# A change to a kernel

A Trainium2 kernel in Tile for eight cores. Each change is traced through the code before it is run; then its result is given, and at the end why.

## The inputs

From the reference program:

~~~python
D_MODEL = 1024
BATCH = 1
SEQ = 256
DEPTH = 1
HEAD_DIM = 64
ROT_DIM = HEAD_DIM // 4
ROPE_THETA = 500000.0
N_HEADS_A = 8
MOBA_BLOCK = 256
MOBA_TOPK = 3
MOBA_CHUNK = 64
DIL_PAIRS = ((128, 1), (512, 4), (2048, 16))
HEADS_PER_GROUP_B = 4
N_HEADS_B = HEADS_PER_GROUP_B * len(DIL_PAIRS)
WIDTH_A = N_HEADS_A * HEAD_DIM
WIDTH_B = N_HEADS_B * HEAD_DIM
WIDTH_B_OUT = HEADS_PER_GROUP_B * HEAD_DIM
IN_COLS = 3 * WIDTH_A + 3 * WIDTH_B + 2 * D_MODEL
N_EXPERTS = 32
TOP_K = 4
D_FF = D_MODEL
SWIGLU_LIMIT = 7.0
SWIGLU_ALPHA = 1.702
EXPERT_BLOCK = 128
NORM_EPS = 1e-5
kernel_name = "moba_dilated_gated_moe_hybrid"
_drawn_inputs = setup_float32
def setup_float32(seed: int = 0) -> dict:
    key = jax.random.key(0)
    ks = jax.random.split(key, 20)
    f32 = jnp.float32
    nrm = lambda k, shape, s: jax.random.normal(k, shape, f32) * s
    L, D, E, F = DEPTH, D_MODEL, N_EXPERTS, D_FF
    return {
        "x": nrm(ks[0], (BATCH, SEQ, D), 1.0),
        "ln_mix_g": 1.0 + nrm(ks[1], (L, D), 0.02),
        "w_in": nrm(ks[2], (L, D, IN_COLS), D ** -0.5),
        "b_gate_a": nrm(ks[3], (L, D), 0.02),
        "b_gate_b": nrm(ks[4], (L, D), 0.02),
        "w_o_a": nrm(ks[5], (L, WIDTH_A, D), WIDTH_A ** -0.5),
        "w_o_b": nrm(ks[6], (L, WIDTH_B_OUT, D), WIDTH_B_OUT ** -0.5),
        "w_out": nrm(ks[7], (L, D, D), D ** -0.5),
        "ln_ffn_g": 1.0 + nrm(ks[8], (L, D), 0.02),
        "w_router": nrm(ks[9], (L, D, E), D ** -0.5),
        "b_router": nrm(ks[10], (L, E), 0.01),
        "w_gate": nrm(ks[11], (L, E, D, F), D ** -0.5),
        "b_gate": nrm(ks[12], (L, E, F), 0.01),
        "w_up": nrm(ks[13], (L, E, D, F), D ** -0.5),
        "b_up": nrm(ks[14], (L, E, F), 0.01),
        "w_down": nrm(ks[15], (L, E, F, D), F ** -0.5),
        "b_down": nrm(ks[16], (L, E, D), 0.01),
        "ln_final_g": 1.0 + nrm(ks[17], (D,), 0.02),
    }
def setup_float32(seed=0):
    import zlib
    import numpy as np
    out = dict(_drawn_inputs(seed))
    spreads = {}
    factors = {'b_gate_a': 8.0,
     'b_gate_b': 21.472,
     'b_gate': 23.994,
     'b_up': 34.946,
     'b_down': 22.798,
     'ln_final_g': 23.799,
     'ln_mix_g': 2.675,
     'b_router': 3.093}
    for name, (base, spread) in spreads.items():
        noise = np.random.default_rng([zlib.crc32(name.encode()), seed]).standard_normal(out[name].shape)
        drawn = base * np.exp(spread * noise) if base else spread * noise
        out[name] = __import__('jax').numpy.asarray(drawn.astype(out[name].dtype))
    for name, factor in factors.items():
        out[name] = (out[name] * factor).astype(out[name].dtype)
    return out
def setup_inputs():
    return {k: jnp.asarray(v).astype(jnp.bfloat16) for k, v in setup_float32(0).items()}
~~~

## The kernel

This version passes the check below. Parts that the changes do not touch are left out, as marked.

~~~python
import numpy as np
import ml_dtypes
from concourse import mybir
import concourse.bass as bass
SH = ("core_a", "core_b", "hbm")
PAIR = ("core_a", "core_b")
ALL = [list(range(8))]
F32 = mybir.dt.float32
F16 = mybir.dt.float16
BF = mybir.dt.bfloat16
I32 = mybir.dt.int32
ALU = mybir.AluOpType
ACTF = mybir.ActivationFunctionType
AX = mybir.AxisListType
EPS = 1e-5
NEG = -1e30
NSLOT = 17
def input_shard_spec():
    return {
        "b_gate_a": (None, PAIR),
        "b_gate_b": (None, PAIR),
        "w_o_a": (None, None, PAIR),
        "w_o_b": (None, None, PAIR),
        "w_out": (None, PAIR, None),
        "w_gate": (None, SH, None, None),
        "b_gate": (None, SH, None),
        "w_up": (None, SH, None, None),
        "b_up": (None, SH, None),
        "w_down": (None, SH, None, None),
        "b_down": (None, SH, None),
    }
def _rope_table():
    inv = 500000.0 ** (-np.arange(8, dtype=np.float64) / 8)
    ang = np.arange(256)[None, :] * inv[:, None]
    C = np.ones((64, 256))
    S = np.zeros((64, 256))
    for j in range(8):
        C[j] = C[j + 8] = np.cos(ang[j])
        S[j] = -np.sin(ang[j])
        S[j + 8] = np.sin(ang[j])
    return np.concatenate([C, S], 1).astype(np.float16)
def kernel(tc, ins, outs):
# ... lines 43 to 46 left out
    with tc.sbuf_pool(name="wts", bufs=1) as wp, tc.sbuf_pool(name="sb", bufs=1) as sb, \
            tc.sbuf_pool(name="wk", bufs=2) as wk, tc.psum_pool(name="ps", bufs=8) as pp:
        def ps(shape, dt=F32):
            full = pp.tile([128, 512 if dt == F32 else 1024], dt, name="ps", tag="ps")
            n = int(np.prod(shape[1:]))
            v = full[0:shape[0], 0:n]
            if len(shape) == 3:
                v = v.rearrange("p (a b) -> p a b", a=shape[1])
            return v
        def slot(name, dt=BF):
            return wp.tile([128, 4096], dt, name=name, tag="w", bufs=NSLOT)
        def v2(ap, a):
            return ap.rearrange("p (a b) -> p a b", a=a)
        slA = slot("slA")
        slB = slot("slB", F16)
        winq = v2(slot("winq")[:], 8)
        wing = v2(slot("wing")[:, 0:2048], 8)
        send = slot("send", F16)[0:64].rearrange("p (h d u t) -> p h d u t", h=4, d=2, u=2)
        recv = slot("recv", F16)[0:64].rearrange("p (r u t) -> p r u t", r=8, u=2)
        slR = slot("slR", F16)[0:64].rearrange("p (u t) -> p u t", u=16)
        slG = slot("slG")
        slP = slot("slP", F16)
        slH = slot("slH")
        slO = slot("slO", F16)
        o_all = v2(slO[0:64, 0:3072], 8)
        slP6 = v2(slO[0:64, 0:1536], 6)
        x_sb = v2(slA[:, 0:2048], 2)
        sp.dma_start(out=x_sb, in_=ins["x"][0].rearrange("(t p) d -> p t d", p=128))
        vec = sb.tile([16, 128], BF, name="vec")
        vecg = sb.tile([4, 128], BF, name="vecg")
        warm = sb.tile([128, 1], F32, name="warm")
        dve.memset(warm[:], 0.0)
        act.dma_start(out=vec[0:8, :], in_=ins["ln_mix_g"][0].rearrange("(k p) -> k p", p=128))
        act.activation(out=warm[:], in_=warm[:], func=ACTF.Exp)
        act.dma_start(out=vec[8:16, :], in_=ins["ln_ffn_g"][0].rearrange("(k p) -> k p", p=128))
# ... lines 82 to 85 left out
        for hf in range(2):
# ... lines 87 to 91 left out
        rope = sb.tile([64, 512], F16, name="rope")
        sp.dma_start(out=rope[:], in_=rope_d[:, :])
        woa = v2(slH[0:64, 0:2048], 8)
        wob = v2(slH[0:64, 2048:3072], 4)
        sp.dma_start(out=woa, in_=ins["w_o_a"][0].rearrange("(h p) c -> p h c", p=64))
        sp.dma_start(out=wob, in_=ins["w_o_b"][0].rearrange("(h p) c -> p h c", p=64))
        wout = v2(sb.tile([128, 2048], BF, name="wout", tag="xT")[:], 2)
        sp.dma_start(out=wout, in_=ins["w_out"][0].rearrange("(i p) c -> p i c", p=128))
        xsh = sb.tile([128, 256], BF, name="xsh")
        for t in range(2):
            sp.dma_start(out=xsh[t * 64:(t + 1) * 64, :],
                         in_=ins["x"][0].rearrange("(n a) (c f) -> n (a c) f", a=16, c=4)
                         [bass.ds(pid + t * 8, 1)].rearrange("n q f -> q (n f)"))
        half = sb.tile([128, 2], F32, name="halfc")
        dve.memset(half[:], -0.5)
        onesf = sb.tile([128, 512], F16, name="onesf")
        dve.memset(onesf[:], 1.0)
        ones = onesf[:, 0:128]
        cst = sb.tile([128, 960], F16, name="cst")
# ... lines 111 to 115 left out
        identb = sb.tile([128, 128], BF, name="identb")
# ... lines 117 to 120 left out
        perm = sb.tile([64, 64], F16, name="perm")
# ... lines 122 to 129 left out
        def late_constants():
            pool.affine_select(out=maskA, in_=v2(zer, 2), pattern=[[128, 2], [-1, 256]], compare_op=ALU.is_ge, fill=NEG,
                               base=0, channel_multiplier=1)
            di = sb.tile([128, 256], I32, name="di", tag="G")
            dm = sb.tile([128, 256], I32, name="dm", tag="Cw")
# ... lines 135 to 153 left out
            pool.affine_select(out=s8, in_=s8, pattern=[[-1, 512]], compare_op=ALU.is_ge, fill=0.0, base=63,
                               channel_multiplier=64)
        def late_loads():
            pool.dma_start(out=wr[:], in_=ins["w_router"][0].rearrange("(k p) e -> p k e", p=128))
            pool.dma_start(out=br[:], in_=ins["b_router"][0:1, :].partition_broadcast(128).rearrange("p o e -> p (o e)")
                           if len(ins["b_router"][0:1, :].partition_broadcast(128).shape) == 3
                           else ins["b_router"][0:1, :].partition_broadcast(128))
            pool.dma_start(out=gf4[:], in_=ins["ln_final_g"][:].rearrange("(h c f) -> c h f", h=2, c=4))
            pool.dma_start(out=bgu[0:8, 0:4, :], in_=ins["b_gate"][0].rearrange("e (k p) -> k e p", p=128))
            pool.dma_start(out=bgu[0:8, 4:8, :], in_=ins["b_up"][0].rearrange("e (k p) -> k e p", p=128))
            pool.dma_start(out=bd[0:4, :], in_=ins["b_down"][0])
        wr = sb.tile([128, 8, 32], BF, name="wr")
        br = sb.tile([128, 32], BF, name="br")
        gf4 = sb.tile([4, 2, 128], BF, name="gf4")
        bgu = sb.tile([128, 8, 128], BF, name="bgu")
        bd = sb.tile([4, 1024], BF, name="bd")
        ss = sb.tile([128, 2], F32, name="ss")
        j0 = wk.tile([128, 1024], F16, name="junk", bufs=1)
        act.activation(out=j0[:], in_=x_sb[:, 0, :], func=ACTF.Square, accum_out=ss[:, 0:1])
        j1 = wk.tile([128, 1024], F16, name="junk2", bufs=1)
        dve.scalar_tensor_tensor(j1[:], x_sb[:, 1, :], 1.0, x_sb[:, 1, :], ALU.mult, ALU.mult, accum_out=ss[:, 1:2])
        ms = sb.tile([128, 2], F32, name="ms")
        dve.tensor_scalar(ms[:], ss[:], 1.0 / 1024, EPS, ALU.mult, ALU.add)
        rstd = sb.tile([128, 2], F32, name="rstd")
        pool.tensor_tensor(rstd[:], ms[:], half[:], ALU.pow)
        late_constants()
        late_loads()
        vps = ps([128, 16], BF)
        pe.transpose(vps, vec[0:16, :], identb[0:16, 0:16])
        vt = sb.tile([128, 20], F32, name="vt")
        dve.tensor_copy(vt[:, 0:16], vps)
        for t in range(2):
            dve.tensor_scalar(xs[:, t, :], x_sb[:, t, :], rstd[:, t:t + 1], None, ALU.mult)
        def transpose_all(src, dst, scale):
            for q in range(2):
                tp = ps([128, 1024], F16)
                for k in range(4):
                    for t in range(2):
                        pe.transpose(tp[:, k * 256 + t * 128:k * 256 + (t + 1) * 128], src(t, q * 4 + k), ident)
                for k in range(4):
                    kk = q * 4 + k
                    if scale is None:
                        if k % 2 == 0:
                            (act.copy if q else dve.tensor_copy)(dst[:, kk:kk + 2, :].rearrange("p a b -> p (a b)"),
                                                                tp[:, k * 256:(k + 2) * 256])
                    elif kk % 2 == 0:
                        dve.tensor_scalar(dst[:, kk, :], tp[:, k * 256:(k + 1) * 256], scale[:, kk:kk + 1], None, ALU.mult)
                    else:
                        act.activation(out=dst[:, kk, :], in_=tp[:, k * 256:(k + 1) * 256], func=ACTF.Copy,
                                       scale=scale[:, kk:kk + 1])
        transpose_all(lambda t, k: xs[:, t, k * 128:(k + 1) * 128], hT, vt[:, 0:8])
        pidv = dve.partition_id()
        par = pidv % 2
        for h in range(4):
            p_ = ps([64, 2, 256])
            for u in range(2):
                for k in range(8):
                    pe.matmul(p_[:, u, :], winq[:, k, u * 256 + h * 64:u * 256 + (h + 1) * 64], hT[:, k, :],
                              start=(k == 0), stop=(k == 7))
            act.copy(send[:, h, 0], p_)
            dve.tensor_copy(send[:, h, 1], p_)
        with tc.collective(replica_groups=ALL, shared_outs=[recv], sems=1) as cc:
            (sem,) = cc.sems
            n = cc.remote_dma_broadcast_einops(recv.rearrange("p r u t -> p r (u t)"),
                                               send.rearrange("p h d u t -> p (h d u t)"), remote_sem=sem,
                                               rearrange="R p (S f) -> S p R f")
            cc.wait_inc(sem, n, acquire=[recv])
        order = []
        for pr in range(2):
            for e in (2 * pr, 2 * pr + 1):
                for hf in range(2):
                    order += [("w_gate", e, hf), ("w_up", e, hf)]
            for hf in range(2):
                order += [("w_down", 2 * pr, hf), ("w_down", 2 * pr + 1, hf)]
        W = {}
        stream = []
        def pull(dst, src):
            d = sp.dma_start(out=dst, in_=src)
            if len(stream) >= 2:
                tc.add_manual_dep(d.ins, stream[-2].ins.name,
                                  mybir.DependencyInfo(mybir.DependencyClass.Sync, mybir.DependencyReason.DATA),
                                  reason="throttle")
            stream.append(d)
        def load_weights(n0, n1):
            for n, (nm, e, hf) in list(enumerate(order))[n0:n1]:
                wsrc = ins[nm][0, e].rearrange("(k p) f -> p k f", p=128)[:, :, hf * 512:(hf + 1) * 512]
                if n < len(order) - 1:
                    w = v2(slot("w")[:], 8)
                    pull(w, wsrc)
                    W[nm, e, hf] = [w[:, k, :] for k in range(8)]
                else:
                    W[nm, e, hf] = []
                    for q in range(2):
                        w = v2(slot("w")[:, 0:2048], 4)
                        pull(w, wsrc[:, q * 4:(q + 1) * 4, :])
                        W[nm, e, hf] += [w[:, k, :] for k in range(4)]
        load_weights(0, NSLOT - 11)
        fi = sb.tile([128, 16], F32, name="fi")
        dve.memset(fi[:], 0.0)
        dve.memset(fi[:, 0:1], 1.0)
        dve.memset(fi[:, 9:10], 1.0)
        flag = sb.tile([128, 3], F32, name="flag")
        dve.tensor_copy(flag[:, 0:1], fi[:, bass.ds(pidv, 1)])
        dve.tensor_copy(flag[:, 1:2], fi[:, bass.ds(par, 1)])
        dve.tensor_copy(flag[:, 2:3], fi[:, bass.ds(par + 8, 1)])
# ... lines 259 to 261 left out
        hbg = sb.tile([128, 4], F32, name="hbg")
        dve.tensor_scalar(hbg[:], gvp, 0.5, None, ALU.mult)
        hb2 = sb.tile([128, 2], F32, name="hb2")
# ... lines 265 to 269 left out
        tg = sb.tile([128, 2, 256], F32, name="tg")
# ... lines 271 to 274 left out
        wrg = sb.tile([128, 8, 32], F16, name="wrg")
        for k in range(8):
            pool.tensor_scalar(wrg[:, k, :], wr[:, k, :], vt[:, 8 + k:9 + k], None, ALU.mult)
        quad = sb.tile([128, 128], F32, name="quad")
        pool.affine_select(out=quad[:].rearrange("p (a b) -> p a b", b=4), in_=ones.rearrange("p (a b) -> p a b", b=4),
                           pattern=[[-4, 32], [0, 4]], compare_op=ALU.is_ge, fill=0.0, base=0, channel_multiplier=1)
        pool.affine_select(out=quad[:].rearrange("p (a b) -> p a b", b=4), in_=quad[:].rearrange("p (a b) -> p a b", b=4),
                           pattern=[[4, 32], [0, 4]], compare_op=ALU.is_ge, fill=0.0, base=3, channel_multiplier=-1)
        rep4 = sb.tile([4, 128], BF, name="rep4")
        dve.tensor_copy(rep4[:].rearrange("p (a b) -> p a b", b=4), ident[0:4, None, 0:4].broadcast_to([4, 32, 4]))
        qkA = slR[:, 0:2, :]
        dve.tensor_copy(qkA, recv[:, 0:2, bass.ds(par, 1), :].rearrange("p r u t -> p r (u t)"))
        vA = slR[:, 2, :]
        dve.tensor_copy(vA, recv[:, 2, bass.ds(par, 1), :].rearrange("p u t -> p (u t)"))
        flat = recv.rearrange("p r u t -> p (r u) t")
        C2 = rope[:, None, 0:256].broadcast_to([64, 2, 256])
        S2 = rope[:, None, 256:512].broadcast_to([64, 2, 256])
        def rope_of(raw, dst, t1, t2, sel=None):
            sw = ps([64, 2, 256])
            pe.matmul(sw, perm[:], raw, start=True, stop=True)
            dve.tensor_tensor(t1, raw, C2, ALU.mult)
            dve.tensor_tensor(t2, sw, S2, ALU.mult)
        qkr = sb.tile([64, 2, 256], F16, name="qkr")
        t1 = slR[:, 3:5, :]
        t2 = slR[:, 5:7, :]
        rope_of(qkA, qkr[:], t1, t2)
        dve.tensor_tensor(qkr[:], t1, t2, ALU.add)
        s1 = slR[:, 8:14, :]
        s2 = slP6
        for j in range(3):
            rope_of(flat[:, 6 + 2 * j:8 + 2 * j, :], s1[:, 2 * j:2 * j + 2, :], s1[:, 2 * j:2 * j + 2, :],
                    s2[:, 2 * j:2 * j + 2, :])
        qB = sb.tile([64, 3, 128], F16, name="qB")
        kB = sb.tile([64, 3, 256], F16, name="kB")
        dve.tensor_tensor(kB[:], s1[:, 3:6, :], s2[:, 3:6, :], ALU.add)
        dve.tensor_tensor(qB[:], s1[:, 0:3, bass.ds(par * 128, 128)], s2[:, 0:3, bass.ds(par * 128, 128)], ALU.add)
        dve.tensor_copy(maskB.rearrange("p (h x) -> p h x", h=1),
                        slG[:, 512:2048].rearrange("p (h x) -> p h x", h=2)[:, bass.ds(par, 1), :])
        sA = ps([128, 2, 256])
        pe.matmul(sA, identb[:], maskA, start=True, stop=False)
        for t in range(2):
            pe.matmul(sA[:, t, :], qkr[:, 0, t * 128:(t + 1) * 128], qkr[:, 1, :], start=False, stop=(t == 1))
        vtp = pp.tile([128, 1024], F16, name="ps", tag="ps")
        vv = vtp[:, 0:512].rearrange("p (t u d) -> p t u d", t=2, u=4)
# ... lines 319 to 322 left out
        V = sb.tile([128, 2, 4, 64], F16, name="V")
# ... lines 324 to 331 left out
        nm = sb.tile([128, 5], F32, name="nm")
        lsum = sb.tile([128, 4], F32, name="lsum")
        P = v2(slP[:, 0:1280], 5)
# ... lines 335 to 337 left out
        nb = sb.tile([128, 3], F32, name="nb")
# ... lines 339 to 345 left out
        nbx = sb.tile([128, 1], F32, name="nbx")
        dve.tensor_reduce(nbx[:], nm[:, 2:5], AX.X, ALU.max)
        dve.tensor_scalar(nb[:, 2:3], nbx[:], -0.125, None, ALU.mult)
        act.activation(out=P[:, 2:4, :], in_=sB0, func=ACTF.Exp, scale=0.125, bias=nb[:, 2:3], accum_out=lsum[:, 2:3])
        act.activation(out=P[:, 4, :], in_=sB1, func=ACTF.Exp, scale=0.125, bias=nb[:, 2:3], accum_out=lsum[:, 3:4])
        lr = sb.tile([128, 3], F32, name="lr")
        lB = sb.tile([128, 1], F32, name="lB")
        dve.reciprocal(lr[:, 0:2], lsum[:, 0:2])
        for t in range(2):
            dve.tensor_scalar(Pn[:, t, :], P[:, t, :], lr[:, t:t + 1], None, ALU.mult)
        tpA = ps([128, 2, 256], F16)
        for kt in range(2):
            for t in range(2):
# ... lines 359 to 368 left out
        oT = ps([64, 384])
        for kt in range(2):
            pe.matmul(oT[:, 0:256], V[:, kt, 0, :], PTa[:, kt, :], start=(kt == 0), stop=(kt == 1))
        for g in range(3):
            for kt in range(2):
                pe.matmul(oT[:, 256:384], V[:, kt, 1 + g, :], PTb[:, g * 2 + kt, :],
                          start=(g == 0 and kt == 0), stop=(g == 2 and kt == 1))
        o_my = sb.tile([64, 384], F16, name="o_my")
        act.copy(o_my[:], oT)
        with tc.collective(replica_groups=ALL, shared_outs=[o_all], sems=1) as cc:
            (sem,) = cc.sems
            n = cc.remote_dma_broadcast_einops(o_all, o_my[:], remote_sem=sem, repeat="R p f -> S p R f")
            cc.wait_inc(sem, n, acquire=[o_all])
        load_weights(NSLOT - 11, len(order))
        mp = ps([128, 2, 256])
        for i in range(2):
            cs = slice(i * 128, (i + 1) * 128)
            for c in range(8):
                pe.matmul(mp[:, i, :], woa[:, (c % 2) * 4 + c // 2, cs], o_all[:, c, 0:256], start=(c == 0), stop=False)
            for h in range(4):
                pe.matmul(mp[:, i, :], wob[:, h, cs], o_all[:, 2 * h:2 * h + 2, 256:384], start=False, stop=(h == 3))
        mixT = sb.tile([128, 2, 256], F16, name="mixT")
        dve.scalar_tensor_tensor(mixT[:], tg[:], 1.0, mp, ALU.add, ALU.mult)
        yx = sb.tile([128, 2, 1024], F16, name="yx", tag="A")
        rx = sb.tile([128, 8, 256], F16, name="rx", tag="B")
        for t in range(2):
            for hf in range(2):
                p_ = ps([128, 512])
                for i in range(2):
                    pe.matmul(p_, mixT[:, i, t * 128:(t + 1) * 128], wout[:, i, hf * 512:(hf + 1) * 512],
                              start=(i == 0), stop=(i == 1))
                if hf == 0:
                    act.activation(out=yx[:, t, 0:512], in_=p_, func=ACTF.Copy, scale=0.5)
                else:
                    dve.tensor_scalar(yx[:, t, 512:1024], p_, 0.5, None, ALU.mult)
        with tc.collective(replica_groups=ALL, shared_outs=[rx[:]], sems=1) as cc:
            (sem,) = cc.sems
            n = 0
            for t in range(2):
                n += cc.remote_dma_broadcast_einops(rx[t * 64:(t + 1) * 64], yx[:, t, :], remote_sem=sem,
                                                    rearrange="R (S a) (c f) -> S (a c) R f", sizes={"c": 4})
            cc.wait_inc(sem, n, acquire=[rx[:]])
        xps = ps([128, 256])
        pe.matmul(xps, identb[:], xsh[:], start=True, stop=False)
        for r in range(8):
            pe.matmul(xps, ident, rx[:, r, :], start=False, stop=(r == 7))
        x2m = sb.tile([128, 256], F16, name="x2m")
        act.copy(x2m[:], xps)
        x2 = sb.tile([128, 2, 1024], F16, name="x2")
        with tc.collective(replica_groups=ALL, shared_outs=[x2[:]], sems=1) as cc:
            (sem,) = cc.sems
            n = 0
            for t in range(2):
                n += cc.remote_dma_broadcast_einops(x2[:, t, :], x2m[t * 64:(t + 1) * 64, :], remote_sem=sem,
                                                    repeat="R (a c) f -> S (R a) (c f)", sizes={"c": 4})
            cc.wait_inc(sem, n, acquire=[x2[:]])
        x2T = sb.tile([128, 8, 256], F16, name="x2T", tag="xT")
        transpose_all(lambda t, k: x2[:, t, k * 128:(k + 1) * 128], x2T, None)
        ss2 = sb.tile([128, 2], F32, name="ss2")
        j2 = wk.tile([128, 1024], F16, name="junk", bufs=1)
        act.activation(out=j2[:], in_=x2[:, 0], func=ACTF.Square, accum_out=ss2[:, 0:1])
        j3 = wk.tile([128, 1024], F16, name="junk2", bufs=1)
        dve.scalar_tensor_tensor(j3[:], x2[:, 1], 1.0, x2[:, 1], ALU.mult, ALU.mult, accum_out=ss2[:, 1:2])
        ms2 = sb.tile([128, 2], F32, name="ms2")
        dve.tensor_scalar(ms2[:], ss2[:], 1.0 / 1024, EPS, ALU.mult, ALU.add)
        rstd2 = sb.tile([128, 2], F32, name="rstd2")
        pool.tensor_tensor(rstd2[:], ms2[:], half[:], ALU.pow)
        lp = ps([128, 2, 32])
        for t in range(2):
            for k in range(8):
                pe.matmul(lp[:, t, :], x2T[:, k, t * 128:(t + 1) * 128], wrg[:, k, :], start=(k == 0), stop=(k == 7))
        lg = sb.tile([128, 2, 32], F32, name="lg")
        top = sb.tile([128, 2, 8], F32, name="top")
        ntop = sb.tile([128, 2], F32, name="ntop")
        ex = sb.tile([128, 2, 32], F32, name="ex")
        msk = sb.tile([128, 2, 32], F16, name="msk")
        pm = sb.tile([128, 2, 32], F32, name="pm")
        lse = sb.tile([128, 2], F32, name="lse")
        rl = sb.tile([128, 2], F32, name="rl")
# ... lines 448 to 456 left out
        ml = sb.tile([128, 2, 4], F16, name="ml")
        dve.tensor_copy(ml[:], msk[:, :, bass.ds(pidv * 4, 4)])
        rp = ps([128, 2, 4])
        pe.matmul(rp[:, 0, :], upper, ml[:, 0, :], start=True, stop=True)
        pe.matmul(rp[:, 1, :], ones, ml[:, 0, :], start=True, stop=False)
        pe.matmul(rp[:, 1, :], upper, ml[:, 1, :], start=False, stop=True)
        big = sb.tile([128, 2, 4], F32, name="big")
        dve.tensor_scalar(big[:], ml[:], -10000.0, 10000.0, ALU.mult, ALU.add)
        rk = sb.tile([128, 2, 4], F32, name="rk")
        dve.tensor_tensor(rk[:], big[:], rp, ALU.add)
        O = sb.tile([128, 8, 64], F16, name="O")
        G = sb.tile([128, 2, 256], F16, name="G", tag="G")
        Cw = sb.tile([128, 8, 64], F16, name="Cw", tag="Cw")
        dve.tensor_tensor(O[:], iota[:, None, :].broadcast_to([128, 8, 64]),
# ... lines 471 to 474 left out
        xg = sb.tile([128, 8, 256], F16, name="xg")
# ... lines 476 to 483 left out
        aT = [None] * 4
        ysb = [None] * 2
        def gate_up(e):
            pgu = []
            for wi, nm_ in enumerate(("w_gate", "w_up")):
                p_ = ps([128, 512])
                pe.matmul(p_, bgu[0:8, wi * 4 + e, :], sel8[0:8, :], start=True, stop=False)
                pgu.append(p_)
            for hf in range(2):
                for wi, nm_ in enumerate(("w_gate", "w_up")):
                    for fb in range(4):
                        f = hf * 4 + fb
                        for k in range(8):
                            pe.matmul(pgu[wi][:, f * 64:(f + 1) * 64], W[nm_, e, hf][k][:, fb * 128:(fb + 1) * 128],
                                      xg[:, k, e * 64:(e + 1) * 64], start=False, stop=(f == 7 and k == 7))
            gh = mo[:, 0, :]
            dve.tensor_scalar(gh, pgu[0], 7.0, 0.5, ALU.min, ALU.mult)
            th = mo[:, 1, :]
            act.activation(out=th, in_=gh, func=ACTF.Tanh, scale=1.702)
            u = mo[:, 2, :]
            dve.tensor_scalar(u, pgu[1], 7.0, -7.0, ALU.min, ALU.max)
            sg = mo[:, 3, :]
            dve.scalar_tensor_tensor(sg, th, 1.0, gh, ALU.add, ALU.mult)
            a = wk.tile([128, 512], F16, name="a", bufs=4)
            dve.scalar_tensor_tensor(a[:], u, 1.0, sg, ALU.add, ALU.mult)
            aT[e] = a
        def down(pr, hf, y):
            p_ = ps([128, 512])
            for j in range(2):
                e = 2 * pr + j
                for k in range(8):
                    pe.matmul(p_[j * 64:(j + 1) * 64, :], aT[e][:, k * 64:(k + 1) * 64], W["w_down", e, hf][k],
                              start=(k == 0), stop=(k == 7))
            o = hf * 512
            act.copy(y[:, o:o + 256], p_[:, 0:256])
            dve.tensor_copy(y[:, o + 256:o + 512], p_[:, 256:512])
        mo = sb.tile([128, 4, 512], F32, name="mo")
        gate_up(0)
        for t in range(2):
            dve.scalar_tensor_tensor(pm[:, t, :], lg[:, t, :], top[:, t, 3:4], ex[:, t, :], ALU.is_ge, ALU.mult,
                                     accum_out=lse[:, t:t + 1])
        dve.reciprocal(rl[:], lse[:])
        pl = sb.tile([128, 2, 4], F32, name="pl")
# ... lines 527 to 530 left out
        for pr in range(2):
# ... lines 532 to 534 left out
        CT = sb.tile([128, 4, 128], F16, name="CT")
        act.copy(CT[:], cp)
        plh = sb.tile([128, 2, 4], F16, name="plh")
        dve.tensor_copy(plh[:], pl[:])
        pT = sb.tile([4, 2, 128], F16, name="pT")
# ... lines 540 to 544 left out
        ysb = [wk.tile([128, 1024], F16, name="y", bufs=2) for _ in range(2)]
        for hf in range(2):
# ... lines 547 to 550 left out
        for hf in range(2):
            for t in range(2):
# ... lines 553 to 555 left out
                pe.matmul(p_, pT[:, t, :], bd[:, cs], start=False, stop=False)
                pe.matmul(p_, CT[:, t, :], ysb[0][:, cs], start=False, stop=False)
                yp[t, hf] = p_
        gfp = ps([128, 256])
        pe.matmul(gfp, rep4[:], gf4[:].rearrange("c h f -> c (h f)"), start=True, stop=True)
        gfin = sb.tile([128, 256], F32, name="gfin")
        act.copy(gfin[:], gfp)
        yo = sb.tile([128, 2, 1024], F16, name="yo", tag="A")
        rc = [sb.tile([128, 8, 128], F16, name=f"rc{hf}", tag=("B" if hf == 0 else "B2")) for hf in range(2)]
        fp = ps([128, 2, 128])
        ss3 = sb.tile([128, 2], F32, name="ss3")
        j4 = wk.tile([128, 128], F32, name="junk3", bufs=1)
        tot = ps([128, 1])
        for hf in range(2):
            cs = slice(hf * 512, (hf + 1) * 512)
            down(1, hf, ysb[1])
            for q in range(2):
                for t in range(2):
                    c2 = slice(hf * 512 + q * 256, hf * 512 + (q + 1) * 256)
                    pe.matmul(yp[t, hf][:, q * 256:(q + 1) * 256], CT[:, 2 + t, :], ysb[1][:, c2], start=False,
                              stop=(q == 1))
            act.copy(yo[:, 0, cs], yp[0, hf])
            dve.tensor_copy(yo[:, 1, cs], yp[1, hf])
            with tc.collective(replica_groups=ALL, shared_outs=[rc[hf][:]], sems=1) as cc:
                (sem,) = cc.sems
                n = 0
                for t in range(2):
                    n += cc.remote_dma_broadcast_einops(rc[hf][t * 64:(t + 1) * 64], yo[:, t, cs], remote_sem=sem,
                                                        rearrange="R (S a) (c f) -> S (a c) R f", sizes={"c": 4})
                cc.wait_inc(sem, n, acquire=[rc[hf][:]])
            for r in range(8):
                pe.matmul(fp[:, hf, :], ident, rc[hf][:, r, :], start=(r == 0), stop=(r == 7))
            act.activation(out=j4[:], in_=fp[:, hf, :], func=ACTF.Square, accum_out=ss3[:, hf:hf + 1])
            pe.matmul(tot, quad[:], ss3[:, hf:hf + 1], start=(hf == 0), stop=(hf == 1))
        ms3 = sb.tile([128, 1], F32, name="ms3")
        dve.tensor_scalar(ms3[:], tot, 1.0 / 1024, EPS, ALU.mult, ALU.add)
        r3 = sb.tile([128, 1], F32, name="r3")
        pool.tensor_tensor(r3[:], ms3[:], half[:, 0:1], ALU.pow)
        fo = sb.tile([128, 256], BF, name="fo")
        fa = sb.tile([128, 2, 1024], BF, name="fa", tag="A")
        dve.scalar_tensor_tensor(fo[:], fp.rearrange("p h f -> p (h f)"), r3[:], gfin[:], ALU.mult, ALU.mult)
        for t in range(2):
            with tc.collective(replica_groups=ALL, shared_outs=[fa[:, t, :]], sems=1) as cc:
                (sem,) = cc.sems
                n = 0
                for hf in range(2):
                    n += cc.remote_dma_broadcast_einops(fa[:, t, hf * 512:(hf + 1) * 512],
                                                        fo[t * 64:(t + 1) * 64, hf * 128:(hf + 1) * 128], remote_sem=sem,
                                                        repeat="R (a c) f -> S (R a) (c f)", sizes={"c": 4})
                cc.wait_inc(sem, n, acquire=[fa[:, t, :]])
            (sp if t == 0 else act).dma_start(out=out[0, t * 128:(t + 1) * 128, :], in_=fa[:, t, :])
~~~

## The check

Each version is built for the chip and then run in the instruction-level simulator with its race detector on. The run must end, and the outputs must be finite and agree with the reference within bounds. A version can fail by a data race, a semaphore race, a deadlock, NaN or inf, wrong values, a read of memory that it has not written, or a refusal by the build. The simulator fills memory that was never written with NaN and refuses most reads of bytes that still belong to an earlier tile. Tile gives a tile its slot at its first write; tiles of one tag take their slots in the order in which the code first writes them, while other ready work may be reordered; a deadlock over slots is found when the kernel is built.

## Change 1, to the kernel above

~~~diff
--- before.py
+++ after.py
@@ -14,7 +14,8 @@
 AX = mybir.AxisListType
 EPS = 1e-5
 NEG = -1e30
-NSLOT = 17
+NSLOT = 20
+NEARLY = NSLOT - 15
 def input_shard_spec():
     return {
         "b_gate_a": (None, PAIR),
@@ -64,12 +65,19 @@
         send = slot("send", F16)[0:64].rearrange("p (h d u t) -> p h d u t", h=4, d=2, u=2)
         recv = slot("recv", F16)[0:64].rearrange("p (r u t) -> p r u t", r=8, u=2)
         slR = slot("slR", F16)[0:64].rearrange("p (u t) -> p u t", u=16)
+        slS = slot("slS", F16)[0:64].rearrange("p (u t) -> p u t", u=16)
         slG = slot("slG")
         slP = slot("slP", F16)
         slH = slot("slH")
         slO = slot("slO", F16)
         o_all = v2(slO[0:64, 0:3072], 8)
-        slP6 = v2(slO[0:64, 0:1536], 6)
+        slP6 = slS[:, 0:6, :]
+        slW = slot("slW")
+        slX = slot("slX", F16)
+        yx = v2(slX[:, 0:2048], 2)
+        rx = v2(slX[:, 2048:4096], 8)
+        slT = slot("slT", F16)
+        x2 = sb.tile([128, 2, 1024], F16, name="x2")
         x_sb = v2(slA[:, 0:2048], 2)
         sp.dma_start(out=x_sb, in_=ins["x"][0].rearrange("(t p) d -> p t d", p=128))
         vec = sb.tile([16, 128], BF, name="vec")
@@ -95,7 +103,7 @@
         wob = v2(slH[0:64, 2048:3072], 4)
         sp.dma_start(out=woa, in_=ins["w_o_a"][0].rearrange("(h p) c -> p h c", p=64))
         sp.dma_start(out=wob, in_=ins["w_o_b"][0].rearrange("(h p) c -> p h c", p=64))
-        wout = v2(sb.tile([128, 2048], BF, name="wout", tag="xT")[:], 2)
+        wout = v2(slW[:, 0:2048], 2)
         sp.dma_start(out=wout, in_=ins["w_out"][0].rearrange("(i p) c -> p i c", p=128))
         xsh = sb.tile([128, 256], BF, name="xsh")
         for t in range(2):
@@ -167,11 +175,16 @@
         gf4 = sb.tile([4, 2, 128], BF, name="gf4")
         bgu = sb.tile([128, 8, 128], BF, name="bgu")
         bd = sb.tile([4, 1024], BF, name="bd")
+        def warm_pe(n):
+            d = ps([128, 512])
+            for _ in range(n):
+                pe.matmul(d, ones, onesf[:], start=True, stop=True)
+        chain = tc.collective(replica_groups=ALL, shared_outs=[recv, o_all, rx, x2[:]], sems=4)
+        chain_cc = chain.__enter__()
+        warm_pe(12)
         ss = sb.tile([128, 2], F32, name="ss")
-        j0 = wk.tile([128, 1024], F16, name="junk", bufs=1)
-        act.activation(out=j0[:], in_=x_sb[:, 0, :], func=ACTF.Square, accum_out=ss[:, 0:1])
-        j1 = wk.tile([128, 1024], F16, name="junk2", bufs=1)
-        dve.scalar_tensor_tensor(j1[:], x_sb[:, 1, :], 1.0, x_sb[:, 1, :], ALU.mult, ALU.mult, accum_out=ss[:, 1:2])
+        act.activation(out=slX[:, 0:1024], in_=x_sb[:, 0, :], func=ACTF.Square, accum_out=ss[:, 0:1])
+        dve.scalar_tensor_tensor(slX[:, 1024:2048], x_sb[:, 1, :], 1.0, x_sb[:, 1, :], ALU.mult, ALU.mult, accum_out=ss[:, 1:2])
         ms = sb.tile([128, 2], F32, name="ms")
         dve.tensor_scalar(ms[:], ss[:], 1.0 / 1024, EPS, ALU.mult, ALU.add)
         rstd = sb.tile([128, 2], F32, name="rstd")
@@ -212,12 +225,12 @@
                               start=(k == 0), stop=(k == 7))
             act.copy(send[:, h, 0], p_)
             dve.tensor_copy(send[:, h, 1], p_)
-        with tc.collective(replica_groups=ALL, shared_outs=[recv], sems=1) as cc:
-            (sem,) = cc.sems
-            n = cc.remote_dma_broadcast_einops(recv.rearrange("p r u t -> p r (u t)"),
+        cc = chain_cc
+        sem = cc.sems[0]
+        n = cc.remote_dma_broadcast_einops(recv.rearrange("p r u t -> p r (u t)"),
                                                send.rearrange("p h d u t -> p (h d u t)"), remote_sem=sem,
                                                rearrange="R p (S f) -> S p R f")
-            cc.wait_inc(sem, n, acquire=[recv])
+        cc.wait_inc(sem, n, acquire=[recv])
         order = []
         for pr in range(2):
             for e in (2 * pr, 2 * pr + 1):
@@ -247,7 +260,7 @@
                         w = v2(slot("w")[:, 0:2048], 4)
                         pull(w, wsrc[:, q * 4:(q + 1) * 4, :])
                         W[nm, e, hf] += [w[:, k, :] for k in range(4)]
-        load_weights(0, NSLOT - 11)
+        load_weights(0, NEARLY)
         fi = sb.tile([128, 16], F32, name="fi")
         dve.memset(fi[:], 0.0)
         dve.memset(fi[:, 0:1], 1.0)
@@ -282,6 +295,7 @@
                            pattern=[[4, 32], [0, 4]], compare_op=ALU.is_ge, fill=0.0, base=3, channel_multiplier=-1)
         rep4 = sb.tile([4, 128], BF, name="rep4")
         dve.tensor_copy(rep4[:].rearrange("p (a b) -> p a b", b=4), ident[0:4, None, 0:4].broadcast_to([4, 32, 4]))
+        warm_pe(14)
         qkA = slR[:, 0:2, :]
         dve.tensor_copy(qkA, recv[:, 0:2, bass.ds(par, 1), :].rearrange("p r u t -> p r (u t)"))
         vA = slR[:, 2, :]
@@ -289,25 +303,25 @@
         flat = recv.rearrange("p r u t -> p (r u) t")
         C2 = rope[:, None, 0:256].broadcast_to([64, 2, 256])
         S2 = rope[:, None, 256:512].broadcast_to([64, 2, 256])
-        def rope_of(raw, dst, t1, t2, sel=None):
+        def rope_of(raw, t1, t2):
             sw = ps([64, 2, 256])
             pe.matmul(sw, perm[:], raw, start=True, stop=True)
             dve.tensor_tensor(t1, raw, C2, ALU.mult)
             dve.tensor_tensor(t2, sw, S2, ALU.mult)
-        qkr = sb.tile([64, 2, 256], F16, name="qkr")
+        qkr = slS[:, 6:8, :]
         t1 = slR[:, 3:5, :]
         t2 = slR[:, 5:7, :]
-        rope_of(qkA, qkr[:], t1, t2)
-        dve.tensor_tensor(qkr[:], t1, t2, ALU.add)
+        rope_of(qkA, t1, t2)
+        dve.tensor_tensor(qkr, t1, t2, ALU.add)
         s1 = slR[:, 8:14, :]
         s2 = slP6
         for j in range(3):
-            rope_of(flat[:, 6 + 2 * j:8 + 2 * j, :], s1[:, 2 * j:2 * j + 2, :], s1[:, 2 * j:2 * j + 2, :],
+            rope_of(flat[:, 6 + 2 * j:8 + 2 * j, :], s1[:, 2 * j:2 * j + 2, :],
                     s2[:, 2 * j:2 * j + 2, :])
-        qB = sb.tile([64, 3, 128], F16, name="qB")
-        kB = sb.tile([64, 3, 256], F16, name="kB")
-        dve.tensor_tensor(kB[:], s1[:, 3:6, :], s2[:, 3:6, :], ALU.add)
-        dve.tensor_tensor(qB[:], s1[:, 0:3, bass.ds(par * 128, 128)], s2[:, 0:3, bass.ds(par * 128, 128)], ALU.add)
+        kB = slS[:, 8:11, :]
+        qB = slS[:, 11:13, :].rearrange("p a b -> p (a b)")[:, 0:384].rearrange("p (g t) -> p g t", g=3)
+        dve.tensor_tensor(kB, s1[:, 3:6, :], s2[:, 3:6, :], ALU.add)
+        dve.tensor_tensor(qB, s1[:, 0:3, bass.ds(par * 128, 128)], s2[:, 0:3, bass.ds(par * 128, 128)], ALU.add)
         dve.tensor_copy(maskB.rearrange("p (h x) -> p h x", h=1),
                         slG[:, 512:2048].rearrange("p (h x) -> p h x", h=2)[:, bass.ds(par, 1), :])
         sA = ps([128, 2, 256])
@@ -348,6 +362,7 @@
         dve.tensor_scalar(nb[:, 2:3], nbx[:], -0.125, None, ALU.mult)
         act.activation(out=P[:, 2:4, :], in_=sB0, func=ACTF.Exp, scale=0.125, bias=nb[:, 2:3], accum_out=lsum[:, 2:3])
         act.activation(out=P[:, 4, :], in_=sB1, func=ACTF.Exp, scale=0.125, bias=nb[:, 2:3], accum_out=lsum[:, 3:4])
+        warm_pe(10)
         lr = sb.tile([128, 3], F32, name="lr")
         lB = sb.tile([128, 1], F32, name="lB")
         dve.reciprocal(lr[:, 0:2], lsum[:, 0:2])
@@ -373,13 +388,12 @@
             for kt in range(2):
                 pe.matmul(oT[:, 256:384], V[:, kt, 1 + g, :], PTb[:, g * 2 + kt, :],
                           start=(g == 0 and kt == 0), stop=(g == 2 and kt == 1))
-        o_my = sb.tile([64, 384], F16, name="o_my")
-        act.copy(o_my[:], oT)
-        with tc.collective(replica_groups=ALL, shared_outs=[o_all], sems=1) as cc:
-            (sem,) = cc.sems
-            n = cc.remote_dma_broadcast_einops(o_all, o_my[:], remote_sem=sem, repeat="R p f -> S p R f")
-            cc.wait_inc(sem, n, acquire=[o_all])
-        load_weights(NSLOT - 11, len(order))
+        o_my = slS[:, 13:15, :].rearrange("p a b -> p (a b)")[:, 0:384]
+        act.copy(o_my, oT)
+        sem = cc.sems[1]
+        n = cc.remote_dma_broadcast_einops(o_all, o_my, remote_sem=sem, repeat="R p f -> S p R f")
+        cc.wait_inc(sem, n, acquire=[o_all])
+        warm_pe(16)
         mp = ps([128, 2, 256])
         for i in range(2):
             cs = slice(i * 128, (i + 1) * 128)
@@ -389,8 +403,6 @@
                 pe.matmul(mp[:, i, :], wob[:, h, cs], o_all[:, 2 * h:2 * h + 2, 256:384], start=False, stop=(h == 3))
         mixT = sb.tile([128, 2, 256], F16, name="mixT")
         dve.scalar_tensor_tensor(mixT[:], tg[:], 1.0, mp, ALU.add, ALU.mult)
-        yx = sb.tile([128, 2, 1024], F16, name="yx", tag="A")
-        rx = sb.tile([128, 8, 256], F16, name="rx", tag="B")
         for t in range(2):
             for hf in range(2):
                 p_ = ps([128, 512])
@@ -401,42 +413,42 @@
                     act.activation(out=yx[:, t, 0:512], in_=p_, func=ACTF.Copy, scale=0.5)
                 else:
                     dve.tensor_scalar(yx[:, t, 512:1024], p_, 0.5, None, ALU.mult)
-        with tc.collective(replica_groups=ALL, shared_outs=[rx[:]], sems=1) as cc:
-            (sem,) = cc.sems
-            n = 0
-            for t in range(2):
-                n += cc.remote_dma_broadcast_einops(rx[t * 64:(t + 1) * 64], yx[:, t, :], remote_sem=sem,
+        sem = cc.sems[2]
+        n = 0
+        for t in range(2):
+            n += cc.remote_dma_broadcast_einops(rx[t * 64:(t + 1) * 64], yx[:, t, :], remote_sem=sem,
                                                     rearrange="R (S a) (c f) -> S (a c) R f", sizes={"c": 4})
-            cc.wait_inc(sem, n, acquire=[rx[:]])
+        cc.wait_inc(sem, n, acquire=[rx])
+        warm_pe(14)
         xps = ps([128, 256])
         pe.matmul(xps, identb[:], xsh[:], start=True, stop=False)
         for r in range(8):
             pe.matmul(xps, ident, rx[:, r, :], start=False, stop=(r == 7))
         x2m = sb.tile([128, 256], F16, name="x2m")
         act.copy(x2m[:], xps)
-        x2 = sb.tile([128, 2, 1024], F16, name="x2")
-        with tc.collective(replica_groups=ALL, shared_outs=[x2[:]], sems=1) as cc:
-            (sem,) = cc.sems
-            n = 0
-            for t in range(2):
-                n += cc.remote_dma_broadcast_einops(x2[:, t, :], x2m[t * 64:(t + 1) * 64, :], remote_sem=sem,
+        sem = cc.sems[3]
+        n = 0
+        for t in range(2):
+            n += cc.remote_dma_broadcast_einops(x2[:, t, :], x2m[t * 64:(t + 1) * 64, :], remote_sem=sem,
                                                     repeat="R (a c) f -> S (R a) (c f)", sizes={"c": 4})
-            cc.wait_inc(sem, n, acquire=[x2[:]])
-        x2T = sb.tile([128, 8, 256], F16, name="x2T", tag="xT")
+        cc.wait_inc(sem, n, acquire=[x2[:]])
+        chain.__exit__(None, None, None)
+        warm_pe(25)
+        x2T = v2(slT[:, 0:2048], 8)
         transpose_all(lambda t, k: x2[:, t, k * 128:(k + 1) * 128], x2T, None)
         ss2 = sb.tile([128, 2], F32, name="ss2")
-        j2 = wk.tile([128, 1024], F16, name="junk", bufs=1)
-        act.activation(out=j2[:], in_=x2[:, 0], func=ACTF.Square, accum_out=ss2[:, 0:1])
-        j3 = wk.tile([128, 1024], F16, name="junk2", bufs=1)
-        dve.scalar_tensor_tensor(j3[:], x2[:, 1], 1.0, x2[:, 1], ALU.mult, ALU.mult, accum_out=ss2[:, 1:2])
+        act.activation(out=slT[:, 2048:3072], in_=x2[:, 0], func=ACTF.Square, accum_out=ss2[:, 0:1])
+        dve.scalar_tensor_tensor(slT[:, 3072:4096], x2[:, 1], 1.0, x2[:, 1], ALU.mult, ALU.mult, accum_out=ss2[:, 1:2])
         ms2 = sb.tile([128, 2], F32, name="ms2")
         dve.tensor_scalar(ms2[:], ss2[:], 1.0 / 1024, EPS, ALU.mult, ALU.add)
         rstd2 = sb.tile([128, 2], F32, name="rstd2")
         pool.tensor_tensor(rstd2[:], ms2[:], half[:], ALU.pow)
+        load_weights(NEARLY, len(order))
         lp = ps([128, 2, 32])
         for t in range(2):
             for k in range(8):
                 pe.matmul(lp[:, t, :], x2T[:, k, t * 128:(t + 1) * 128], wrg[:, k, :], start=(k == 0), stop=(k == 7))
+        warm_pe(6)
         lg = sb.tile([128, 2, 32], F32, name="lg")
         top = sb.tile([128, 2, 8], F32, name="top")
         ntop = sb.tile([128, 2], F32, name="ntop")
@@ -464,6 +476,7 @@
         dve.tensor_scalar(big[:], ml[:], -10000.0, 10000.0, ALU.mult, ALU.add)
         rk = sb.tile([128, 2, 4], F32, name="rk")
         dve.tensor_tensor(rk[:], big[:], rp, ALU.add)
+        warm_pe(4)
         O = sb.tile([128, 8, 64], F16, name="O")
         G = sb.tile([128, 2, 256], F16, name="G", tag="G")
         Cw = sb.tile([128, 8, 64], F16, name="Cw", tag="Cw")
@@ -502,22 +515,26 @@
             act.activation(out=th, in_=gh, func=ACTF.Tanh, scale=1.702)
             u = mo[:, 2, :]
             dve.tensor_scalar(u, pgu[1], 7.0, -7.0, ALU.min, ALU.max)
-            sg = mo[:, 3, :]
+            sg = mo[:, 1, :]
             dve.scalar_tensor_tensor(sg, th, 1.0, gh, ALU.add, ALU.mult)
             a = wk.tile([128, 512], F16, name="a", bufs=4)
             dve.scalar_tensor_tensor(a[:], u, 1.0, sg, ALU.add, ALU.mult)
             aT[e] = a
-        def down(pr, hf, y):
-            p_ = ps([128, 512])
-            for j in range(2):
-                e = 2 * pr + j
-                for k in range(8):
-                    pe.matmul(p_[j * 64:(j + 1) * 64, :], aT[e][:, k * 64:(k + 1) * 64], W["w_down", e, hf][k],
-                              start=(k == 0), stop=(k == 7))
+        def down_mm(p_, pr, hf, j, ks):
+            for k in ks:
+                pe.matmul(p_[j * 64:(j + 1) * 64, :], aT[2 * pr + j][:, k * 64:(k + 1) * 64], W["w_down", 2 * pr + j, hf][k],
+                          start=(k == 0), stop=(k == 7))
+        def down_out(p_, hf, y):
             o = hf * 512
             act.copy(y[:, o:o + 256], p_[:, 0:256])
             dve.tensor_copy(y[:, o + 256:o + 512], p_[:, 256:512])
-        mo = sb.tile([128, 4, 512], F32, name="mo")
+        def down(pr, hf, y):
+            p_ = ps([128, 512])
+            for k in range(8):
+                for j in range(2):
+                    down_mm(p_, pr, hf, j, [k])
+            down_out(p_, hf, y)
+        mo = sb.tile([128, 3, 512], F32, name="mo")
         gate_up(0)
         for t in range(2):
             dve.scalar_tensor_tensor(pm[:, t, :], lg[:, t, :], top[:, t, 3:4], ex[:, t, :], ALU.is_ge, ALU.mult,
@@ -560,15 +577,15 @@
         pe.matmul(gfp, rep4[:], gf4[:].rearrange("c h f -> c (h f)"), start=True, stop=True)
         gfin = sb.tile([128, 256], F32, name="gfin")
         act.copy(gfin[:], gfp)
-        yo = sb.tile([128, 2, 1024], F16, name="yo", tag="A")
-        rc = [sb.tile([128, 8, 128], F16, name=f"rc{hf}", tag=("B" if hf == 0 else "B2")) for hf in range(2)]
+        slY = slot("slY", F16)
+        yo = v2(slY[:, 0:2048], 2)
+        rc = [v2(slY[:, 2048 + hf * 1024:3072 + hf * 1024], 8) for hf in range(2)]
         fp = ps([128, 2, 128])
         ss3 = sb.tile([128, 2], F32, name="ss3")
         j4 = wk.tile([128, 128], F32, name="junk3", bufs=1)
         tot = ps([128, 1])
-        for hf in range(2):
+        def combine(hf):
             cs = slice(hf * 512, (hf + 1) * 512)
-            down(1, hf, ysb[1])
             for q in range(2):
                 for t in range(2):
                     c2 = slice(hf * 512 + q * 256, hf * 512 + (q + 1) * 256)
@@ -576,31 +593,42 @@
                               stop=(q == 1))
             act.copy(yo[:, 0, cs], yp[0, hf])
             dve.tensor_copy(yo[:, 1, cs], yp[1, hf])
-            with tc.collective(replica_groups=ALL, shared_outs=[rc[hf][:]], sems=1) as cc:
-                (sem,) = cc.sems
-                n = 0
-                for t in range(2):
-                    n += cc.remote_dma_broadcast_einops(rc[hf][t * 64:(t + 1) * 64], yo[:, t, cs], remote_sem=sem,
-                                                        rearrange="R (S a) (c f) -> S (a c) R f", sizes={"c": 4})
-                cc.wait_inc(sem, n, acquire=[rc[hf][:]])
+            n = 0
+            for t in range(2):
+                n += cc.remote_dma_broadcast_einops(rc[hf][t * 64:(t + 1) * 64], yo[:, t, cs], remote_sem=cc.sems[hf],
+                                                    rearrange="R (S a) (c f) -> S (a c) R f", sizes={"c": 4})
+            cc.wait_inc(cc.sems[hf], n, acquire=[rc[hf]])
+        def reduce(hf):
             for r in range(8):
                 pe.matmul(fp[:, hf, :], ident, rc[hf][:, r, :], start=(r == 0), stop=(r == 7))
             act.activation(out=j4[:], in_=fp[:, hf, :], func=ACTF.Square, accum_out=ss3[:, hf:hf + 1])
             pe.matmul(tot, quad[:], ss3[:, hf:hf + 1], start=(hf == 0), stop=(hf == 1))
+        fo = sb.tile([128, 256], BF, name="fo")
+        fa = v2(slot("slF")[:, 0:2048], 2)
+        tail = tc.collective(replica_groups=ALL, shared_outs=[rc[0], rc[1], fa[:, 0, :], fa[:, 1, :]], sems=4)
+        cc = tail.__enter__()
+        down(1, 0, ysb[1])
+        combine(0)
+        pd = ps([128, 512])
+        down_mm(pd, 1, 1, 0, range(8))
+        reduce(0)
+        down_mm(pd, 1, 1, 1, range(8))
+        down_out(pd, 1, ysb[1])
+        combine(1)
+        warm_pe(8)
+        reduce(1)
         ms3 = sb.tile([128, 1], F32, name="ms3")
         dve.tensor_scalar(ms3[:], tot, 1.0 / 1024, EPS, ALU.mult, ALU.add)
         r3 = sb.tile([128, 1], F32, name="r3")
         pool.tensor_tensor(r3[:], ms3[:], half[:, 0:1], ALU.pow)
-        fo = sb.tile([128, 256], BF, name="fo")
-        fa = sb.tile([128, 2, 1024], BF, name="fa", tag="A")
         dve.scalar_tensor_tensor(fo[:], fp.rearrange("p h f -> p (h f)"), r3[:], gfin[:], ALU.mult, ALU.mult)
         for t in range(2):
-            with tc.collective(replica_groups=ALL, shared_outs=[fa[:, t, :]], sems=1) as cc:
-                (sem,) = cc.sems
-                n = 0
-                for hf in range(2):
-                    n += cc.remote_dma_broadcast_einops(fa[:, t, hf * 512:(hf + 1) * 512],
-                                                        fo[t * 64:(t + 1) * 64, hf * 128:(hf + 1) * 128], remote_sem=sem,
-                                                        repeat="R (a c) f -> S (R a) (c f)", sizes={"c": 4})
-                cc.wait_inc(sem, n, acquire=[fa[:, t, :]])
+            n = 0
+            for hf in range(2):
+                n += cc.remote_dma_broadcast_einops(fa[:, t, hf * 512:(hf + 1) * 512],
+                                                    fo[t * 64:(t + 1) * 64, hf * 128:(hf + 1) * 128],
+                                                    remote_sem=cc.sems[2 + t],
+                                                    repeat="R (a c) f -> S (R a) (c f)", sizes={"c": 4})
+            cc.wait_inc(cc.sems[2 + t], n, acquire=[fa[:, t, :]])
             (sp if t == 0 else act).dma_start(out=out[0, t * 128:(t + 1) * 128, :], in_=fa[:, t, :])
+        tail.__exit__(None, None, None)
~~~

### Trace

1. Hunks in order.
- Header: `NSLOT` 17 to 20, `NEARLY = 5`.
- Slots: new `slS`, `slW`, `slX`, `slT` on tag "w"; `slP6` moves from `slO` to `slS`; `yx` and `rx` become halves of `slX`; `x2` is declared early.
- `wout` moves to `slW`.
- New `warm_pe`; `chain` opens with four shared buffers and four semaphores; the norm-square scratch goes to `slX`.
- The `recv` exchange uses `cc.sems[0]`; `load_weights(0, NEARLY)`.
- `rope_of` loses `dst`; `qkr`, `kB`, `qB`, `o_my` live in `slS`.
- The `o_all`, `rx`, `x2` exchanges use `sems[1..3]`; the chain exits; `x2T` and the second scratch go to `slT`; the second `load_weights` moves below `rstd2`.
- `sg` shares `mo[:, 1, :]`; `mo` shrinks to three rows; `down` is split.
- Tail: `yo`, `rc` in `slY`, `fa` in `slF`, one collective `tail`, reordered reduce, `warm_pe(8)`.

2. Slot supply. Tiles other than weights before the tail: slA, slB, winq, wing, send, recv, slR, slS, slG, slP, slH, slO, slW, slX, slT, which is 15. With 5 early weights the total is 20 = `NSLOT`, so none of these waits for a release. `slT` is first written by `transpose_all(..., x2T, None)`, after weights 0 to 4, and takes the last slot if nothing was freed sooner.

3. Later slots. `order` has 24 entries and the last splits in two, so there are 25 weight tiles; 20 remain, then slY and slF: 22 tiles need 22 releases. The fifteen named tiles supply 15. Does `slT` block, since its readers `lp` stand after the loads in the code? The loads wait on the SP queue, while `lp` runs on PE and needs `x2T` and `wrg`, neither produced by a blocked load. Tiles 5 to 19 of the weight list (`w_up` of expert 1 and on) take those 15. Tiles 20 to 24 need releases from weights 0 to 3, which `gate_up(0)` reads and which are already loaded, and one more from `gate_up(1)`. slY and slF take two further slots that `gate_up(1)` frees. No load waits on its own consumer.

4. SBUF bytes. Added: 3 slots × 8192 = 24576. Removed: tag xT 4096, junk 2048, junk2 2048, tag A 4096, tag B 4096, B2 2048, `qkr` 1024, `qB` 768, `kB` 1536, `o_my` 768, `mo` 2048. The sum is 24576. The change is exactly neutral on printed tiles. The left-out lines could still use tag A, B or xT, which cannot be seen; nothing printed does after the change.

5. `slS` overlaps. In units of 256 columns: `s2` 0 to 5, `qkr` 6 to 7, `kB` 8 to 10, `qB` first 384 of 11 to 12, `o_my` first 384 of 13 to 14. All disjoint and all within 16. Each is written before it is read: `qkr` by the `ALU.add` of `t1, t2`, `kB` and `qB` by their adds, `o_my` by `act.copy(o_my, oT)`. The old first pass wrote nothing to `dst`, so dropping that argument loses no write.

6. Early ready for peers. A single chain means that a peer may write `o_all`, `rx` and `x2` as soon as it reaches that phase. Can a local access still touch those bytes? Formerly `slP6` lay on `slO`; it is now on `slS`, and no printed line writes `slO` locally. The squares write `slX[:, 0:2048]`, while `rx` is `slX[:, 2048:4096]`. `x2` is its own tile with no local writer. `recv` has only the exchange. The early permission is harmless.

7. Phase semaphores. `sems[0]` to `sems[3]` each serve one exchange and one `wait_inc`; the `x2` and `rx` phases add both `t` into one `n` before waiting. In the tail, `sems[0]` and `sems[1]` serve `rc`, `sems[2]` and `sems[3]` serve `fa`. A fast peer entering phase 2 increments another semaphore than phase 1's, so it cannot satisfy the wrong wait.

8. Local send buffers. `send`, `slS` and `slX` are reused only through slot recycling, and a tile's release depends on all its accessors, the send's read among them. `x2m` has no later writer. `yo` uses separate columns per `hf`, and `fo` is written once. Nothing overwrites a source in flight.

9. `warm_pe`. Operands `ones` and `onesf` are fp16 from SBUF, 128 by 128 and 128 by 512, output 512 fp32 = one bank, legal under the bank limit in the Trainium skill's PSUM page. `dve.memset(onesf[:], 1.0)` precedes. The result is never read and each group opens and closes in its own bank, so other open groups keep their bits.

10. PSUM supply in the tail. `yp` holds four banks. `gfp` is freed by the `gfin` copy, `p_` by `down_out`. Then `combine(0)` frees `yp[0,0]` and `yp[1,0]`. At `reduce(0)`: `yp[*,1]`, `pd`, `fp`, `tot` are live, five of eight. At `warm_pe(8)`, `fp` and `tot` remain after the copies. There is no cycle.

11. `down` interleaves `j` per `k`: does the `start` of `j=1` clear the bits of `j=0`? Outputs are partitions 0 to 63 and 64 to 127, separate quadrants, and the PSUM page states that a first matmul clears only the quadrants it writes. For `pd`, `reduce(0)` falls between the two halves but writes `fp` and `tot`, other banks. `fp[:, 1, :]` starts after `fp[:, 0, :]` is complete, and clearing bits leaves data.

12. `sg` over `th`: `dve.scalar_tensor_tensor(sg, th, 1.0, gh, ...)` has output and first input at identical addresses, fp32, elementwise. The shifted-overlap hazard that the VectorE page describes does not arise. `u` is row 2 and `gh` row 0, so three rows suffice.

13. Tail data. `yo` is `slY[:, 0:2048]`; `rc[0]` 2048 to 3071, `rc[1]` 3072 to 4095. Peers' writes miss `yo`. `combine` reads `cc` at call time, after `cc = tail.__enter__()`. `combine(1)` reads `ysb[1]` columns that `down_out(pd, 1, ysb[1])` wrote. Every core sends half 0 before waiting for half 0, so a send queued behind that wait closes no cycle. The output DMAs read `fa[:, t, :]` after its `wait_inc`.

14. Weighing. No printed line gives a fault. The riskiest new access is peers' writes into `rx` and `o_all` permitted from the chain's entry; it is closed by `slP6 = slS[:, 0:6, :]` and the split of `slX`. Residual doubt lies in a collective held open across ordinary work, on which the Trainium skill does not say, and in exact SBUF neutrality with some tiles unseen. The forecast is a pass.

Verdict before the run: it passes the check (chance of passing: 72 in 100).

### Result

The version passed the check.

## Why change 1 passed

A near version was refused by the build:

~~~text
ValueError: Not enough space for pool "wk" with 8.5 kb per partition, max_allocated=0 in MemoryType.SB. There was 3.8125 kb per partition left
Pool allocated at kernel.py:57
~~~

From that version to this one:

~~~diff
--- before.py
+++ after.py
@@ -304,23 +304,23 @@
         C2 = rope[:, None, 0:256].broadcast_to([64, 2, 256])
         S2 = rope[:, None, 256:512].broadcast_to([64, 2, 256])
-        def rope_of(raw, dst, t1, t2, sel=None):
+        def rope_of(raw, t1, t2):
             sw = ps([64, 2, 256])
             pe.matmul(sw, perm[:], raw, start=True, stop=True)
             dve.tensor_tensor(t1, raw, C2, ALU.mult)
             dve.tensor_tensor(t2, sw, S2, ALU.mult)
-        qkr = sb.tile([64, 2, 256], F16, name="qkr")
+        qkr = slS[:, 6:8, :]
         t1 = slR[:, 3:5, :]
         t2 = slR[:, 5:7, :]
-        rope_of(qkA, qkr[:], t1, t2)
-        dve.tensor_tensor(qkr[:], t1, t2, ALU.add)
+        rope_of(qkA, t1, t2)
+        dve.tensor_tensor(qkr, t1, t2, ALU.add)
         s1 = slR[:, 8:14, :]
         s2 = slP6
         for j in range(3):
-            rope_of(flat[:, 6 + 2 * j:8 + 2 * j, :], s1[:, 2 * j:2 * j + 2, :], s1[:, 2 * j:2 * j + 2, :],
+            rope_of(flat[:, 6 + 2 * j:8 + 2 * j, :], s1[:, 2 * j:2 * j + 2, :],
                     s2[:, 2 * j:2 * j + 2, :])
-        qB = sb.tile([64, 3, 128], F16, name="qB")
-        kB = sb.tile([64, 3, 256], F16, name="kB")
-        dve.tensor_tensor(kB[:], s1[:, 3:6, :], s2[:, 3:6, :], ALU.add)
-        dve.tensor_tensor(qB[:], s1[:, 0:3, bass.ds(par * 128, 128)], s2[:, 0:3, bass.ds(par * 128, 128)], ALU.add)
+        kB = slS[:, 8:11, :]
+        qB = slS[:, 11:13, :].rearrange("p a b -> p (a b)")[:, 0:384].rearrange("p (g t) -> p g t", g=3)
+        dve.tensor_tensor(kB, s1[:, 3:6, :], s2[:, 3:6, :], ALU.add)
+        dve.tensor_tensor(qB, s1[:, 0:3, bass.ds(par * 128, 128)], s2[:, 0:3, bass.ds(par * 128, 128)], ALU.add)
         dve.tensor_copy(maskB.rearrange("p (h x) -> p h x", h=1),
                         slG[:, 512:2048].rearrange("p (h x) -> p h x", h=2)[:, bass.ds(par, 1), :])
@@ -389,8 +389,8 @@
                 pe.matmul(oT[:, 256:384], V[:, kt, 1 + g, :], PTb[:, g * 2 + kt, :],
                           start=(g == 0 and kt == 0), stop=(g == 2 and kt == 1))
-        o_my = sb.tile([64, 384], F16, name="o_my")
-        act.copy(o_my[:], oT)
+        o_my = slS[:, 13:15, :].rearrange("p a b -> p (a b)")[:, 0:384]
+        act.copy(o_my, oT)
         sem = cc.sems[1]
-        n = cc.remote_dma_broadcast_einops(o_all, o_my[:], remote_sem=sem, repeat="R p f -> S p R f")
+        n = cc.remote_dma_broadcast_einops(o_all, o_my, remote_sem=sem, repeat="R p f -> S p R f")
         cc.wait_inc(sem, n, acquire=[o_all])
         warm_pe(16)
@@ -516,5 +516,5 @@
             u = mo[:, 2, :]
             dve.tensor_scalar(u, pgu[1], 7.0, -7.0, ALU.min, ALU.max)
-            sg = mo[:, 3, :]
+            sg = mo[:, 1, :]
             dve.scalar_tensor_tensor(sg, th, 1.0, gh, ALU.add, ALU.mult)
             a = wk.tile([128, 512], F16, name="a", bufs=4)
@@ -535,5 +535,5 @@
                     down_mm(p_, pr, hf, j, [k])
             down_out(p_, hf, y)
-        mo = sb.tile([128, 4, 512], F32, name="mo")
+        mo = sb.tile([128, 3, 512], F32, name="mo")
         gate_up(0)
         for t in range(2):
~~~

The easiest place to break was SBUF space, because `NSLOT = 20` adds three tiles of 8192 bytes, 24576 bytes per partition. The tiles that `sb` no longer holds, the dropped row of `mo` and the two scratch tiles of `wk` must pay for them.

The message gives the rule: pool "wk" needed 8.5 KiB and 3.8125 KiB was left. The 8.5 recounts from the code: `a` 4 × 1024, `y` 2 × 2048 and `junk3` 512 bytes make 8704. The refused version was 4.6875 KiB short. Its differing lines still allocated `qkr` 1024, `qB` 768, `kB` 1536, `o_my` 768 and a fourth row of `mo` 2048, together 6144 bytes.

This version places the first four in columns of `slS` that were already paid for, for example `kB = slS[:, 8:11, :]`, and `sg = mo[:, 1, :]` allows the three-row `mo`. The remainder becomes 9.8125 KiB, so `wk` fits with likely 1.3125 KiB spare. The views do not collide: `s2` has blocks 0 to 5, `qkr` 6 to 7, `kB` 8 to 10, `qB` 11 to 12, `o_my` 13 to 14. `sg` overwrites `th` elementwise at identical addresses.

On a chip. No chip run of this version is shown, and a pass in the simulator leaves that open.

The trace in hindsight. The forecast was right. Step 4 decided it: 18432 removed in tags and scratch plus 6144 in the moved tiles and the dropped row of `mo` is 24576, as recounted, and steps 5 and 12 close the aliasing that pays for it. Step 14 nevertheless ranks peers' writes first and leaves space as a residual doubt; the run settles that doubt.

Step 13 is false in "a send queued behind that wait": `cc.wait_inc` without blocking executes nothing and holds no engine. It makes later accesses of the acquired `rc[hf]` wait for the count. Step 4 rested partly on left-out lines for tags A, B and xT; the message's figures are compatible with its total but do not by themselves show that those tags are gone. The open collective held across other work is settled for the checker only.

To carry over. When a change adds slots to a pool, sum in bytes what it adds against every tile and tag it drops, and check that tiles moved into a slot occupy columns no live view uses.
